# A change to a kernel

A Trainium2 kernel in raw Bass. Each change is traced through the code before it is run; then its result is given, and at the end why.

## The inputs

From the reference program:

~~~python
D_MODEL = 1024
BATCH = 1
SEQ = 512
DEPTH = 1
N_HEADS = 8
N_KV = 2
GQ = N_HEADS // N_KV
HD = 64
Q_WIDTH = N_HEADS * HD
KV_WIDTH = N_KV * HD
WINDOW = 128
BLK = 128
N_FGROUPS = 4
FG_DIM = 128
F_WIDTH = N_FGROUPS * FG_DIM
N_BUCKETS = 32
MAX_DIST = 128
D_FF = 2816
EPS = 1e-6
NEG = -1e30
IN_WIDTH = Q_WIDTH + 2 * KV_WIDTH + F_WIDTH + 2 * D_MODEL
kernel_name = "hybrid_window_gqa_fnet_gated_macaron"
_drawn_inputs = setup_inputs
def setup_inputs(seed: int = 0) -> dict:
    key = jax.random.key(seed)
    ks = jax.random.split(key, 20)
    f32 = jnp.float32
    def w(k, shape, fan_in):
        return jax.random.normal(k, shape, f32) * (fan_in ** -0.5)
    def gain(k, shape):
        return 1.0 + 0.02 * jax.random.normal(k, shape, f32)
    return {
        "x": jax.random.normal(ks[0], (BATCH, SEQ, D_MODEL), f32),
        "g_ffn1": gain(ks[1], (DEPTH, D_MODEL)),
        "w_up1": w(ks[2], (DEPTH, D_MODEL, 2 * D_FF), D_MODEL),
        "w_down1": w(ks[3], (DEPTH, D_FF, D_MODEL), D_FF),
        "g_mix": gain(ks[4], (DEPTH, D_MODEL)),
        "w_in": w(ks[5], (DEPTH, D_MODEL, IN_WIDTH), D_MODEL),
        "b_gate": 0.01 * jax.random.normal(ks[6], (DEPTH, 2 * D_MODEL), f32),
        "sink": 0.5 * jax.random.normal(ks[7], (DEPTH, N_HEADS), f32),
        "rel_bias": 0.5 * jax.random.normal(ks[8], (N_BUCKETS, N_HEADS), f32),
        "w_branch_a": w(ks[9], (DEPTH, Q_WIDTH, D_MODEL), Q_WIDTH),
        "w_branch_b": w(ks[10], (DEPTH, F_WIDTH, D_MODEL), F_WIDTH),
        "w_out": w(ks[11], (DEPTH, D_MODEL, D_MODEL), D_MODEL),
        "g_ffn2": gain(ks[12], (DEPTH, D_MODEL)),
        "w_up2": w(ks[13], (DEPTH, D_MODEL, 2 * D_FF), D_MODEL),
        "w_down2": w(ks[14], (DEPTH, D_FF, D_MODEL), D_FF),
        "g_final": gain(ks[15], (D_MODEL,)),
    }
def setup_inputs(seed=0):
    import zlib
    import numpy as np
    out = dict(_drawn_inputs(seed))
    spreads = {}
    factors = {'g_ffn1': 6.11,
     'g_mix': 7.208,
     'b_gate': 64.0,
     'sink': 8.0,
     'g_ffn2': 7.717,
     'g_final': 8.168}
    for name, (base, spread) in spreads.items():
        noise = np.random.default_rng([zlib.crc32(name.encode()), seed]).standard_normal(out[name].shape)
        drawn = base * np.exp(spread * noise) if base else spread * noise
        out[name] = __import__('jax').numpy.asarray(drawn.astype(out[name].dtype))
    for name, factor in factors.items():
        out[name] = (out[name] * factor).astype(out[name].dtype)
    return out
~~~

## The kernel

This version passes the check below. Parts that the changes do not touch are left out, as marked.

~~~python
from contextlib import ExitStack
import numpy as np
import concourse.bass as bass
from concourse import mybir
F32 = mybir.dt.float32
F32R = mybir.dt.float32r
ACT = mybir.ActivationFunctionType
ALU = mybir.AluOpType
P = 128
SEQ, D_MODEL, D_FF = 512, 1024, 2816
N_HEADS, N_KV, HD = 8, 2, 64
GQ = N_HEADS // N_KV
BLK = WINDOW = 128
N_BUCKETS, MAX_DIST = 32, 128
N_FGROUPS, FG_DIM = 4, 128
Q_WIDTH, KV_WIDTH, F_WIDTH = N_HEADS * HD, N_KV * HD, N_FGROUPS * FG_DIM
EPS, NEG = 1e-6, -1e30
DK = D_MODEL // P
FK = D_FF // P
# ... lines 20 to 28 stand in the diff
UP_GRANULES = 2 * DIRECT + SLOTS * PAIRS
G_UP = [0, None]
G_DOWN = [UP_GRANULES, None]
G_F = G_DOWN[0] + SLOTS * DK
# ... lines 33 to 37 left out
G_UP[1] = G_OUT + DK
G_DOWN[1] = G_UP[1] + UP_GRANULES
G_WIN = [g + 2 * DIRECT for g in G_UP]
G_END = G_DOWN[1] + SLOTS * DK
O_UP = [0, None]
O_DOWN = [2 * DIRECT, None]
# ... lines 44 to 49 left out
O_UP[1] = O_OUT + DK
O_DOWN[1] = O_UP[1] + 2 * DIRECT
NORM_FFN1, NORM_MIX, NORM_FFN2, NORM_FINAL = range(4)
B_SUM, B_RSTD = 4, 5
B_CH, B_POS = 4, 6
B_S = 4
B_PT, B_O = [2, 6], 3
# ... lines 57 to 67 stand in the diff
X_BANKS = 6
X_ORDER = [("h", 0), ("w", 0), ("h", 1), ("h", 2), ("x", 0), ("h", 3), ("h", 4), ("x", 1), ("h", 5),
           ("h", 6), ("s", 0), ("h", 7), ("x", 2), ("w", 1), ("x", 3), ("x", 4), ("s", 1), ("s", 2),
           ("s", 3), ("x", 5), ("x", 6), ("x", 7), ("w", 2), ("s", 4), ("s", 5), ("s", 6), ("s", 7),
           ("w", 3)]
NREL = 2 * WINDOW + 1
ROWS = 4 * DK + 2 * DK
# ... lines 75 to 133 left out
        return GQ
    return DK
def landed(g):
# ... lines 137 to 143 stand in the diff
def turn_index(u, b):
    return sum(len(window(v // N_KV)[0]) for v in range(u)) + b
def build(nc, io):
    x, out = io["x"], io["out"]
    w_up = [io["w_up1"][0].rearrange("(k p) n -> p k n", p=P), io["w_up2"][0].rearrange("(k p) n -> p k n", p=P)]
    w_down = [io["w_down1"][0].rearrange("(k p) n -> p k n", p=P), io["w_down2"][0].rearrange("(k p) n -> p k n", p=P)]
# ... lines 150 to 155 left out
    with ExitStack() as ctx:
# ... lines 157 to 167 left out
        consts, _, _ = place("consts", [P, ROWS], F32)
# ... lines 169 to 184 left out
        t_sum, _, _ = place("t_sum", [P, 8, HK, HALF], F32, h_at)
        t_lo, _, _ = place("t_lo", [P, 7, HK, HALF], F32R, h_at)
        raw, _, _ = place("raw", [P, SLOTS, DK, P], F32)
        w_hi, _, _ = place("w_hi", [P, SLOTS, DK, P], F32R)
        w_lo, _, _ = place("w_lo", [P, SLOTS, DK, P], F32R)
        rstd, _, _ = place("rstd", [P, SEQ], F32)
# ... lines 191 to 199 left out
        bias_row, br_at, _ = place("bias_row", [N_HEADS, SEQ], F32)
        assert br_at + SEQ * 4 == ua_at + 3 * SEQ * 4
        gate_t, up_t = [ga_t, gb_t], [ua_t, ub_t]
# ... lines 203 to 210 left out
        a_hi, act_at, a_size = place("a_hi", [P, FK * SEQ], F32R)
        a_lo, al_at, _ = place("a_lo", [P, FK * SEQ], F32R)
        a_t, _, _ = place("a_t", [P, FK * SEQ], F32, al_at)
# ... lines 214 to 255 left out
        banks = [ctx.enter_context(nc.psum_tensor(f"bank{i}", [P, SEQ], F32)) for i in range(8)]
        def sem(name):
            return ctx.enter_context(nc.semaphore(name))
        x_landed = [sem(f"x_landed{i}") for i in range(4)]
        gain_landed = sem("gain_landed")
# ... lines 261 to 266 stand in the diff
        sum_added, rinv_ready = sem("sum_added"), sem("rinv_ready")
        w_hi_ready, h_hi_ready, sq_ready = sem("w_hi_ready"), sem("h_hi_ready"), sem("sq_ready")
        silu_ready, a_hi_ready, gate_ready = sem("silu_ready"), sem("a_hi_ready"), sem("gate_ready")
        proj_hi_ready, tab_hi_ready, exp_ready = sem("proj_hi_ready"), sem("tab_hi_ready"), sem("exp_ready")
        pt_hi_ready, o_hi_ready, ab_hi_ready = sem("pt_hi_ready"), sem("o_hi_ready"), sem("ab_hi_ready")
        even_copied, y_hi_ready, m_hi_ready = sem("even_copied"), sem("y_hi_ready"), sem("m_hi_ready")
        last_squared, y_rows_ready, scaled_act = sem("last_squared"), sem("y_rows_ready"), sem("scaled_act")
        w_lo_ready, h_lo_ready, x_ready = sem("w_lo_ready"), sem("h_lo_ready"), sem("x_ready")
        out_read, product_ready, a_lo_ready = sem("out_read"), sem("product_ready"), sem("a_lo_ready")
        gain_ready, consts_ready, row_ready = sem("gain_ready"), sem("consts_ready"), sem("row_ready")
# ... lines 277 to 284 left out
        w_used, turned, bias_done = sem("w_used"), sem("turned"), sem("bias_done")
        gain_turned, consts_turned = sem("gain_turned"), sem("consts_turned")
# ... lines 287 to 291 left out
        normed, t_formed, t_hi_ready, t_lo_ready = sem("normed"), sem("t_formed"), sem("t_hi_ready"), sem("t_lo_ready")
        s13_ready, s2_ready, s4_ready = sem("s13_ready"), sem("s2_ready"), sem("s4_ready")
        p1_done, p1_ready, c11_done, c11_read = sem("p1_done"), sem("p1_ready"), sem("c11_done"), sem("c11_read")
        u2_ready, u3_ready, z_read, c12_ready = sem("u2_ready"), sem("u3_ready"), sem("z_read"), sem("c12_ready")
        gates_ready, win_ready = sem("gates_ready"), sem("win_ready")
        block = ctx.enter_context(nc.Block())
        def tile(t, m):
            if isinstance(m, int):
                return t[:, m * SEQ:(m + 1) * SEQ]
            return t[:, bass.ds(m * SEQ, SEQ)]
# ... lines 302 to 308 stand in the diff
            return ap.rearrange("p (b t) -> p b t", b=2)
        def x_bank(m):
# ... lines 311 to 321 left out
        def _(sp):
# ... lines 323 to 326 left out
            def up(r, it, j, n=0):
                g = G_UP[r] + j
                col = it * (2 * P) + (j // 2) * P + (j % 2) * D_FF
                cols = slice(col, col + P) if isinstance(it, int) else bass.ds(sp.snap(col), P)
                load(g, raw[:, g % SLOTS, :, :], w_up[r][:, :, cols], it, n)
            def window_loads(r, q, it=0):
                if q == 1:
                    sp.wait_ge(w_lo_ready, G_WIN[r])
                elif q:
                    sp.wait_ge(w_lo_ready, G_WIN[r] + window_count(q - 2, G1) + 1 + 2 * SLOTS * it)
                for a, group, at_, row in ((0, G0, 0, 0), (0, G1, 0, HK), (1, G1, HK, HK), (1, G3, HK, 0)):
                    col = (DIRECT + q) * P + a * D_FF + 2 * P * it
                    cols = slice(col, col + P) if isinstance(it, int) else bass.ds(sp.snap(col), P)
                    sp.dma_start(pair_raw[q % 2][:, pair_slot(r, group), at_:at_ + HK, :],
                                 w_up[r][:, row:row + HK, cols]).then_inc(pair_landed[q % 2], 16)
# ... lines 342 to 349 stand in the diff
                sp.dma_start(x_rows[:, :, c * w:(c + 1) * w], xv[:, :, c * w:(c + 1) * w]).then_inc(x_landed[c], 16)
                if c == 0:
                    up(0, 0, 0)
            for r in range(2):
# ... lines 354 to 367 left out
                if r == 1:
                    sp.wait_ge(w_used, G_UP[1])
                window_loads(r, 0)
                window_loads(r, 1)
                with sp.Fori(0, PAIRS // 2 - 1) as it:
                    window_loads(r, 2, it)
# ... lines 374 to 381 stand in the diff
                        down(r, m, j, SLOTS)
                if r == 1:
# ... lines 384 to 404 left out
                with sp.Fori(0, DK // 2) as pair:
                    for i in range(2):
                        g = G_A + 2 * i
                        cols = bass.ds(sp.snap(pair * (2 * P) + (gates_at + i * P)), P)
                        load(g, raw[:, g % SLOTS, :, :], w_in[:, :, cols], pair, SLOTS)
                        g = G_A + 2 * i + 1
                        cols = bass.ds(sp.snap(pair * (2 * P) + i * P), P)
# ... lines 412 to 418 left out
            for h in range(2):
                for c in range(2):
                    cols = slice(c * D_MODEL // 2, (c + 1) * D_MODEL // 2)
# ... lines 422 to 425 left out
            sp.wait_ge(out_stored, 16 * 2 * TB)
        @block.scalar
        def _(act):
            def copy(dst, src, scale=1.0):
                return nc.scalar.activation(dst, src, ACT.Copy, scale=scale)
            def split_hi(g, it=0, n=0):
                s, static = g % SLOTS, isinstance(it, int)
                nk = granule_tiles(g + n * it if static else g)
# ... lines 434 to 439 stand in the diff
                    act.wait_ge(a_second[at_a % SLOTS // 2], 16 * turn_ + 16)
                if g >= SLOTS:
                    act.wait_ge(w_used, g - SLOTS + 1 + n * it)
                copy(w_hi[:, s, 0:nk, :], raw[:, s, 0:nk, :]).then_inc(w_hi_ready, 1)
# ... lines 444 to 465 left out
            for piece in X_ORDER:
                if piece[0] == "h":
                    x_hi(piece[1])
                elif piece[0] == "s":
# ... lines 470 to 504 stand in the diff
                    act.dma_start(bias_rows[:, i * (P // 8):(i + 1) * (P // 8), :],
# ... lines 506 to 512 stand in the diff
            def group_hi(r, q, group, it=0):
                slot = pair_slot(r, group)
                nk = HK if group == G3 else DK
                if group == G0:
                    act.wait_ge(s2_ready, PAIRS * r + q + 1 + 2 * it)
                elif group == G1:
                    act.wait_ge(pair_landed[q % 2], 64 * (PAIRS // 2 * r + q // 2 + 1) + 64 * it)
                elif group == G2:
                    act.wait_ge(s13_ready, 2 * (PAIRS * r + q + 1) + 4 * it)
                else:
                    act.wait_ge(s4_ready, PAIRS * r + q + 1 + 2 * it)
                count = G_WIN[r] + window_count(q, group)
                act.wait_ge(w_used, count - SLOTS + 1 + (1 if q == 1 and group == G0 else 0) + 2 * SLOTS * it)
                copy(w_hi[:, slot, 0:nk, :], pair_raw[q % 2][:, slot, 0:nk, :]).then_inc(w_hi_ready, 1)
# ... lines 527 to 543 left out
            def pair_frame(r, q, it=0):
# ... lines 545 to 551 left out
                group_hi(r, q + 1, G1, it)
            def a_rounded(r, c):
                tiles = slice(2 * c * SEQ, (2 * c + 2) * SEQ)
# ... lines 555 to 561 stand in the diff
                    act.wait_ge(win_ready, PAIRS * r + 2 * c + 2 - DIRECT)
                else:
                    act.wait_ge(product_ready, DIRECT * r + 2 * c + 2)
                copy(a_hi[:, tiles], a_t[:, tiles]).then_inc(a_hi_ready, 1)
# ... lines 566 to 588 stand in the diff
                dst = y_rows[:, :, m * P:(m + 1) * P] if isinstance(m, int) else y_rows[:, :, bass.ds(m * P, P)]
                copy(dst, banks[6 + odd][:, :].rearrange("p (t d) -> p t d", t=TB)).then_inc(y_rows_ready, 1)
            def ffn_down(r, it, first=False, last=False, n=2 * SLOTS):
                for j in range(2):
# ... lines 593 to 601 left out
                    nrm = NORM_MIX if r == 0 else NORM_FINAL
                    square_free(nrm, m)
                    act.wait_ge(out_read, O_DOWN[r] + j + 1 + 2 * it)
                    residual(nrm, m, j, first and j == 0)
# ... lines 606 to 613 stand in the diff
                    pair_frame(r, 2, it)
                last_pair(r)
                if r == 0:
                    act.wait_ge(consts_ready, 1)
# ... lines 618 to 743 left out
        def _(dve):
            vec = nc.vector
            def split_lo(g, it=0, n=0):
                s = g % SLOTS
                nk = granule_tiles(g + n * it if isinstance(it, int) else g)
                dve.wait_ge(w_hi_ready, g + 1 + n * it)
                vec.tensor_tensor(w_lo[:, s, 0:nk, :], raw[:, s, 0:nk, :], w_hi[:, s, 0:nk, :].bitcast(F32),
                                  ALU.subtract).then_inc(w_lo_ready, 1)
            def lo(dst, full, hi):
                return vec.tensor_tensor(dst, full, hi.bitcast(F32), ALU.subtract)
            def new_h_lo(n, m):
                dve.wait_ge(h_hi_ready, m + (DK * n + 1))
                hi_t, lo_t = h_of(n)
                vec.scalar_tensor_tensor(out=tile(lo_t, m), in0=tile(xT, m), scalar=gain(n, m),
                                         in1=tile(hi_t, m).bitcast(F32), op0=ALU.mult,
# ... lines 759 to 768 stand in the diff
            def mean(n, blocks=(0, TB), nth=0):
                t0, t1 = blocks
                dve.wait_ge(sum_done, n + 1 + nth)
                vec.tensor_scalar(var[:, t0:t1], banks[B_SUM][:, 2 * t0:2 * t1:2], 1.0 / D_MODEL, EPS, ALU.mult,
                                  ALU.add).then_inc(var_ready, 1)
            dve.wait_ge(gain_turned, 1)
            vec.tensor_copy(consts[:, 0:DK], banks[0][:, 0:DK]).then_inc(gain_ready, 1)
            dve.wait_ge(gain_ready, 1)
            for piece in X_ORDER:
                m = piece[1]
                if piece[0] == "h":
                    dve.wait_ge(h_hi_ready, m + 1)
                    vec.scalar_tensor_tensor(out=tile(hf_lo, m), in0=banks[x_bank(m)][:, :], scalar=gain(NORM_FFN1, m),
                                             in1=tile(hf_hi, m).bitcast(F32), op0=ALU.mult,
                                             op1=ALU.subtract).then_inc(h_lo_ready, 1)
                elif piece[0] == "x":
# ... lines 785 to 842 stand in the diff
                a11, a22 = blk[:, pair_slot(r, G0), 0:HK, :], blk[:, pair_slot(r, G1), HK:DK, :]
                a21, s13 = blk[:, pair_slot(r, G3), HK:DK, :], blk[:, pair_slot(r, G2), :, :]
                dve.wait_ge(pair_landed[q % 2], 64 * (PAIRS // 2 * r + q // 2 + 1) + 64 * it)
                vec.tensor_tensor(s13[:, HK:DK, :], a11, a21, ALU.subtract).then_inc(s13_ready, 1)
                vec.tensor_tensor(s13[:, 0:HK, :], a21, a22, ALU.add).then_inc(s13_ready, 1)
            def group_lo(r, q, group, it=0):
                slot = pair_slot(r, group)
                nk = HK if group == G3 else DK
                if group == G1:
                    dve.wait_ge(s4_ready, PAIRS * r + q + 1 + 2 * it)
                dve.wait_ge(w_hi_ready, G_WIN[r] + window_count(q, group) + 1 + 2 * SLOTS * it)
                vec.tensor_tensor(w_lo[:, slot, 0:nk, :], pair_raw[q % 2][:, slot, 0:nk, :],
                                  w_hi[:, slot, 0:nk, :].bitcast(F32), ALU.subtract).then_inc(w_lo_ready, 1)
# ... lines 856 to 867 left out
            def c12(r, q, it=0):
                dve.wait_ge(u2_ready, PAIRS * r + q + 1 + 2 * it)
                dve.wait_ge(w_used, G_WIN[r] + window_count(q, G3) + 1 + 2 * SLOTS * it)
                vec.tensor_tensor(gate_t[q % 2][:, HALF:SEQ], banks[z_bank(r, q % 2)][:, HALF:SEQ], u2_t[:, q % 2, :],
                                  ALU.add).then_inc(c12_ready, 1)
            def swiglu(r, q, it=0):
# ... lines 874 to 876 left out
                vec.tensor_tensor(tile(a_t, DIRECT + q + 2 * it), gate_t[q % 2][:, :], up_t[q % 2][:, :],
                                  ALU.mult).then_inc(win_ready, 1)
# ... lines 879 to 886 stand in the diff
                    c12(r, q - 1, it)
                group_lo(r, q + 1, G0, it)
                group_lo(r, q, G3, it)
# ... lines 890 to 892 left out
            def a_rest(r, i):
                tiles = slice(2 * CONV[i] * SEQ, (2 * CONV[i] + 2) * SEQ)
                dve.wait_ge(a_hi_ready, len(CONV) * r + i + 1)
                lo(a_lo[:, tiles], a_t[:, tiles], a_hi[:, tiles]).then_inc(a_lo_ready, 1)
            def last_pair(r):
# ... lines 898 to 923 stand in the diff
            def ffn_down(r, it, last=False, n=2 * SLOTS):
                nrm = NORM_MIX if r == 0 else NORM_FINAL
                for j in range(2):
                    g, o, m = G_DOWN[r] + SLOTS * j, O_DOWN[r] + j, 2 * it + j
# ... lines 928 to 932 left out
                    dve.wait_ge(w_used, g + SLOTS + n * it)
                    residual(nrm, m, o, 0.5)
                    if nrm < NORM_FINAL:
                        dve.wait_ge(out_read, o + 1 + 2 * it)
# ... lines 937 to 944 stand in the diff
                    pair_frame(r, 2, it)
                last_pair(r)
# ... lines 947 to 1119 left out
        def _(pool):
# ... lines 1121 to 1128 left out
            for n in range(4):
# ... lines 1130 to 1134 left out
                for i in range(2 if n == NORM_FINAL else 1):
                    blocks = slice(2 * i, 2 * i + 2) if n == NORM_FINAL else slice(0, TB)
                    pool.wait_ge(var_ready, n + 1 + i)
                    nc.gpsimd.tensor_tensor(rinv[:, blocks], var[:, blocks], half[:, blocks],
# ... lines 1139 to 1151 stand in the diff
                        s2, s3 = blk[:, pair_slot(r, G0), HK:DK, :], blk[:, pair_slot(r, G2), HK:DK, :]
                        pool.wait_ge(s13_ready, 2 * (PAIRS * r + q) + 1)
                        nc.gpsimd.tensor_tensor(s2, a22, s3, ALU.subtract).then_inc(s2_ready, 1)
                        pool.wait_ge(s2_ready, PAIRS * r + q + 1)
                        nc.gpsimd.tensor_tensor(blk[:, pair_slot(r, G3), 0:HK, :], a12, s2,
                                                ALU.subtract).then_inc(s4_ready, 1)
        @block.tensor
        def _(pe):
# ... lines 1160 to 1168 left out
            def granule(g, out_ap, x_parts, first=True, last=True, it=0, n=0, tiles=None, x_ready_at=None, done=True,
                        by_tile=False,
                        between=None):
                s = g % SLOTS
                tiles = tiles if tiles is not None else range(granule_tiles(g))
                pe.wait_ge(w_hi_ready, g + 1 + n * it)
                for i, k in enumerate(tiles):
                    if between and by_tile:
                        between(k)
                    if x_ready_at:
                        x_ready_at(k)
                    xh, xl = x_parts(k)
                    nc.tensor.matmul(out_ap, w_hi[:, s, k, :], xh, start=first and i == 0, stop=False)
                    mm = nc.tensor.matmul(out_ap, w_hi[:, s, k, :], xl, start=False, stop=False)
                    if by_tile:
                        if i == 0:
                            pe.wait_ge(w_lo_ready, g + 1 + n * it)
                        mm = nc.tensor.matmul(out_ap, w_lo[:, s, k, :], xh, start=False,
                                              stop=last and i == len(tiles) - 1)
                if not by_tile:
                    if between:
                        between()
                    pe.wait_ge(w_lo_ready, g + 1 + n * it)
                for i, k in enumerate(() if by_tile else tiles):
                    mm = nc.tensor.matmul(out_ap, w_lo[:, s, k, :], x_parts(k)[0], start=False,
                                          stop=last and i == len(tiles) - 1)
                if done:
                    mm.then_inc(w_used, 1)
                return mm
# ... lines 1198 to 1246 left out
            def ffn_up(r, it, first=False, n=SLOTS):
                nrm = NORM_FFN1 if r == 0 else NORM_FFN2
                for j in range(SLOTS):
                    g, o = G_UP[r] + j, O_UP[r] + j
                    if not first or o - 3 > 0:
                        pe.wait_ge(out_read, o - 3 + n * it)
                    if first and r == 0 and j >= 2:
                        pe.wait_ge(x_ready, DK)
                    granule(g, banks[o % BANKS][:, :], hf_parts, it=it, n=n, by_tile=first and j == 0,
                            x_ready_at=h_ready(nrm) if first and j == 0 else None,
                            between=x_rest if first and r == j == 0 else
                            (lambda: spread_factors(nrm)) if first and j == 3 else None)
                    if first and j == 2:
                        sum_squares(nrm)
                        if r == 0:
                            other_constants()
            def product(r, q, it, group, at_, t, out_ap, first=True):
                slot, hi, lo_ = pair_slot(r, group), t_hi[:, t, :, :], t_lo[:, t, :, :]
# ... lines 1265 to 1272 stand in the diff
                    nc.tensor.matmul(out_ap, w_hi[:, slot, at_ + k, :], lo_[:, k, :], start=False, stop=False,
                                     skip_group_check=not first)
                pe.wait_ge(w_lo_ready, ready)
                for k in range(HK):
                    mm = nc.tensor.matmul(out_ap, w_lo[:, slot, at_ + k, :], hi[:, k, :], start=False, stop=k == HK - 1, skip_group_check=not first)
                return mm
            def last_product(r, q, it=0):
                pe.wait_ge(z_read, PAIRS * r + q + 1 + 2 * it)
                product(r, q, it, G3, 0, T_B22, banks[z_bank(r, q % 2)][:, HALF:SEQ], first=False).then_inc(w_used, 1)
            def pair_frame(r, q, it=0):
# ... lines 1283 to 1289 left out
                product(r, q, it, G0, HK, T_2, y_ap).then_inc(w_used, 1)
                if q:
                    last_product(r, q - 1, it)
                pe.wait_ge(p1_ready, PAIRS * r + q + 1 + 2 * it)
                product(r, q, it, G1, 0, T_B21, x_ap, first=False).then_inc(c11_done, 1)
# ... lines 1295 to 1307 stand in the diff
                    pe.wait_ge(y_rows_ready, m - 1)
                for t in range(TB):
                    mm = nc.tensor.transpose(banks[6 + odd][:, t * P:(t + 1) * P],
                                             gate_t[odd][:, t * P:(t + 1) * P], ident[:, :])
                mm.then_inc(y_turned, 1)
            def ffn_down(r, it, first=False, last=False, n=2 * SLOTS):
                for c in range(2):
                    if last and c == 1:
# ... lines 1316 to 1331 stand in the diff
            for r in range(2):
                ffn_up(r, 0, first=True)
                with pe.Fori(1, DIRECT // 2) as it:
# ... lines 1335 to 1480 left out
            def finish(h):
# ... lines 1482 to 1494 left out
                for t in (2 * h, 2 * h + 1):
                    mm = nc.tensor.transpose(banks[7][:, t * P:(t + 1) * P], gate_t[1][:, t * P:(t + 1) * P],
                                             ident[:, :])
                mm.then_inc(y_turned, 1)
# ... lines 1499 to 1507 stand in the diff
                    if j == SLOTS - 1:
                        mm.then_inc(last_done, 1)
# ... lines 1510 to 1516 left out
def kernel(**inputs):
# ... lines 1518 to 1523 left out
    for name, a in host.items():
        arrays[f"in_{name}_dram"] = a
        io[name] = nc.dram_tensor(f"in_{name}_dram", a.shape, mybir.dt.from_np(a.dtype), kind="ExternalInput").ap()
    io["out"] = nc.dram_tensor("out_dram", (1, SEQ, D_MODEL), F32, kind="ExternalOutput").ap()
# ... lines 1528 to 1530 left out
~~~

## The check

Each version is built for the chip and then run in the instruction-level simulator with its race detector on. The run must end, and the outputs must be finite and agree with the reference within bounds. A version can fail by a data race, a semaphore race, a deadlock, NaN or inf, wrong values, a read of memory that it has not written, or a refusal by the build. The simulator fills memory that was never written with NaN and refuses most reads of bytes that still belong to an earlier tile.

## Change 1, to the kernel above

~~~diff
--- before.py
+++ after.py
@@ -20,9 +20,9 @@
 TB = SEQ // P
 SLOTS = 4
 BANKS = 4
-DOWN_PARTS = [6, 6, 5, 5]
-DOWN_AT = [sum(DOWN_PARTS[:i]) for i in range(len(DOWN_PARTS))]
-assert sum(DOWN_PARTS) == FK and len(DOWN_PARTS) == SLOTS
+DOWN_TILES = [list(range(14, 20)), list(range(2, 8)), list(range(8, 14)), [20, 21, 0, 1]]
+DOWN_PARTS = [len(tiles) for tiles in DOWN_TILES]
+assert sorted(sum(DOWN_TILES, [])) == list(range(FK)) and len(DOWN_PARTS) == SLOTS
 DIRECT = 6
 PAIRS = FK - DIRECT
 assert DIRECT % 2 == 0 and PAIRS % 2 == 0
@@ -57,11 +57,12 @@
 B_B = [1, 0, 7]
 HALF = SEQ // 2
 T_B11, T_2, T_B21, T_4, T_1, T_3, T_B22, T_B12 = range(8)
-T_ORDER = [T_B11, T_1, T_2, T_B21, T_4, T_3, T_B22]
+T_HI_ORDER = [T_B11, T_1, T_B21, T_2, T_4, T_3, T_B22]
+T_LO_ORDER = [T_B11, T_2, T_B21, T_4, T_1, T_3, T_B22]
 HK = DK // 2
 G0, G1, G2, G3 = range(4)
 W_X, W_Y = [4, 5], [6, 7]
-CONV = [0, 1, 2, 3, 4, 5, 7, 8, 6, 9, 10]
+CONV = [7, 8, 9, 1, 2, 3, 4, 5, 6, 0, 10]
 NPOS = SEQ // 2 + 2
 CH_AT = TB * 2 * NPOS
 TABLE = CH_AT + 2 * FG_DIM
@@ -137,7 +138,7 @@
     return 16 * (g // SLOTS + 1 - PAIRS * sum(g >= down for down in G_DOWN))
 def window_count(q, group):
     if group == G3:
-        return SLOTS * (q + 1)
+        return SLOTS * (q + 1) - (q == PAIRS - 1)
     if group == G0:
         return SLOTS * q - 1 if q else 0
     return SLOTS * q + group
@@ -261,6 +262,7 @@
         rows_landed, buckets_landed, sink_landed = sem("rows_landed"), sem("buckets_landed"), sem("sink_landed")
         raw_landed = [sem(f"raw_landed{i}") for i in range(SLOTS)]
         q_second, a_second = [sem(f"q_second{i}") for i in range(GQ)], [sem(f"a_second{i}") for i in range(2)]
+        down_second = sem("down_second")
         bias_stored, bias_landed, tables_landed = sem("bias_stored"), sem("bias_landed"), sem("tables_landed")
         out_stored = sem("out_stored")
         ident_ready, fills_ready = sem("ident_ready"), sem("fills_ready")
@@ -302,7 +304,7 @@
         def h_of(n):
             return (h_hi, h_lo) if n == NORM_MIX else (hf_hi, hf_lo)
         def z_bank(r, p):
-            return (O_DOWN[r] + 2 + p) % BANKS
+            return (O_DOWN[r] + p) % BANKS
         def pair_slot(r, group):
             return (G_WIN[r] + group) % SLOTS
         def halves(ap):
@@ -342,8 +344,12 @@
             def down(r, m, j, n=0):
                 g = G_DOWN[r] + j
                 cols = slice(m * P, (m + 1) * P) if isinstance(m, int) else bass.ds(sp.snap(m * P), P)
-                k0, nk = DOWN_AT[j], DOWN_PARTS[j]
+                k0, nk = DOWN_TILES[j][0], DOWN_PARTS[j] if j < SLOTS - 1 else 2
                 load(g, raw[:, g % SLOTS, 0:nk, :], w_down[r][:, k0:k0 + nk, cols], m, n)
+                if j == SLOTS - 1:
+                    k1 = DOWN_TILES[j][2]
+                    cols = slice(m * P, (m + 1) * P) if isinstance(m, int) else bass.ds(sp.snap(m * P), P)
+                    sp.dma_start(raw[:, g % SLOTS, nk:2 * nk, :], w_down[r][:, k1:k1 + nk, cols]).then_inc(down_second, 16)
             xv = x[0].rearrange("(t p) d -> p t d", p=P)
             for c in range(4):
                 w = D_MODEL // 4
@@ -374,8 +380,6 @@
                     window_loads(r, 3, it)
                 sp.wait_ge(s4_ready, PAIRS * (r + 1))
                 for j in range(SLOTS):
-                    if j == SLOTS - 1:
-                        sp.wait_ge(w_lo_ready, G_DOWN[r] + 1)
                     down(r, 0, j)
                 with sp.Fori(1, DK) as m:
                     for j in range(SLOTS):
@@ -434,6 +438,9 @@
                 act.wait_ge(raw_landed[s], landed(g) + 4 * n * it)
                 if static and G_Q <= g + n * it < G_Q + GQ:
                     act.wait_ge(q_second[g + n * it - G_Q], 16)
+                for r, at_down in enumerate(G_DOWN):
+                    if at_down <= g < at_down + SLOTS * DK and g % SLOTS == SLOTS - 1:
+                        act.wait_ge(down_second, 16 * (DK * r + (g - at_down) // SLOTS + 1) + 16 * (n // SLOTS) * it)
                 at_a = g - G_A if not static or n == 0 else g + n * it - G_A
                 if 0 <= at_a < 2 * DK and at_a % 2:
                     turn_ = at_a // SLOTS + (0 if static else it)
@@ -470,35 +477,43 @@
                     x_square(piece[1])
                 elif piece[0] == "w":
                     split_hi(piece[1])
-            def ffn_up(r, it, n=SLOTS):
-                for j in range(2):
-                    g, o = G_UP[r] + 2 * j, O_UP[r] + 2 * j
-                    d = 2 * it + j if isinstance(it, int) else -1
-                    if d == DIRECT - 3:
-                        t_rounded(r, T_B11)
-                    elif d == DIRECT - 2:
-                        t_rounded(r, T_1)
-                        t_rounded(r, T_2)
-                    elif d == DIRECT - 1:
-                        t_rounded(r, T_B21)
-                        t_rounded(r, T_4)
-                    if d < DIRECT - 2:
-                        split_hi(g + SLOTS, it, n)
-                    elif d == DIRECT - 2:
-                        group_hi(r, 0, G0)
-                    else:
-                        group_hi(r, 0, G2)
-                    act.wait_ge(out_read, o + 1 + n * it)
-                    nc.scalar.activation(gate_t[j][:, :], gate_t[j][:, :], ACT.Silu).then_inc(silu_ready, 1)
-                    if d < DIRECT - 2:
-                        split_hi(g + 1 + SLOTS, it, n)
-                    elif d == DIRECT - 2:
-                        group_hi(r, 0, G1)
-                    if r == 0 and d >= 2:
-                        bias_pieces(2 * (d - 2), 2)
-                if d == DIRECT - 1:
-                    t_rounded(r, T_3)
-                    t_rounded(r, T_B22)
+            def direct_hi(r, j):
+                split_hi(G_UP[r] + j)
+            def silu(r, d):
+                act.wait_ge(out_read, O_UP[r] + 2 * d + 1)
+                nc.scalar.activation(gate_t[d % 2][:, :], gate_t[d % 2][:, :], ACT.Silu).then_inc(silu_ready, 1)
+            def direct_pairs(r):
+                for j in (4, 5, 6):
+                    direct_hi(r, j)
+                silu(r, 0)
+                silu(r, 1)
+                direct_hi(r, 7)
+                if r == 0:
+                    bias_pieces(0, 2)
+                t_rounded(r, T_B11)
+                direct_hi(r, 8)
+                t_rounded(r, T_1)
+                if r == 0:
+                    bias_pieces(2, 2)
+                t_rounded(r, T_B21)
+                direct_hi(r, 9)
+                t_rounded(r, T_2)
+                silu(r, 2)
+                if r == 0:
+                    bias_pieces(4, 2)
+                t_rounded(r, T_4)
+                direct_hi(r, 10)
+                t_rounded(r, T_3)
+                t_rounded(r, T_B22)
+                silu(r, 3)
+                direct_hi(r, 11)
+                if r == 0:
+                    bias_pieces(6, 2)
+                group_hi(r, 0, G0)
+                silu(r, 4)
+                group_hi(r, 0, G1)
+                group_hi(r, 0, G2)
+                silu(r, 5)
             def bias_pieces(piece, count):
                 act.wait_ge(row_ready, 1)
                 for i in range(piece, piece + count):
@@ -506,7 +521,7 @@
                                   bias_row[:, :].unsqueeze(1).broadcast_to([N_HEADS, P // 8, SEQ])
                                   ).then_inc(bias_stored, 16)
             def t_rounded(r, t):
-                act.wait_ge(normed, 2 * HK * (r + 1))
+                act.wait_ge(normed, 2 * HK * r + (HK if t in (T_B11, T_1) else 2 * HK))
                 if t in (T_1, T_2, T_4, T_3):
                     act.wait_ge(t_formed, 4 * r + 1 + [T_1, T_2, T_4, T_3].index(t))
                 copy(t_hi[:, t, :, :], t_sum[:, t, :, :]).then_inc(t_hi_ready, 1)
@@ -555,7 +570,7 @@
                 if c < 6:
                     act.wait_ge(w_used, G_WIN[r] + window_count(PAIRS - 1, [G0, G0, G1, G1, G2, G2][c]) + 1)
                 elif c == 6:
-                    act.wait_ge(w_used, G_DOWN[r] + 1)
+                    act.wait_ge(w_used, G_WIN[r] + window_count(PAIRS - 1, G3) + 1)
                 else:
                     act.wait_ge(w_lo_ready, G_WIN[r] + window_count(PAIRS - 2, G3) + 1)
                 if 2 * c + 1 >= DIRECT:
@@ -566,23 +581,25 @@
             def last_pair(r):
                 q, g = PAIRS - 1, G_DOWN[r]
                 group_hi(r, q, G2)
+                a_rounded(r, CONV[0])
                 first_product(r, q)
-                a_rounded(r, CONV[0])
-                split_hi(g)
+                a_rounded(r, CONV[1])
                 silu_c12(r, q - 1)
                 group_hi(r, q, G3)
-                a_rounded(r, CONV[1])
+                split_hi(g)
+                a_rounded(r, CONV[2])
+                a_rounded(r, CONV[3])
                 silu_c11(r, q)
-                a_rounded(r, CONV[2])
                 split_hi(g + 1)
-                a_rounded(r, CONV[3])
+                a_rounded(r, CONV[4])
+                a_rounded(r, CONV[5])
+                a_rounded(r, CONV[6])
                 split_hi(g + 2)
-                for i in (4, 5, 6):
+                for i in (7, 8):
                     a_rounded(r, CONV[i])
                 silu_c12(r, q)
-                act.wait_ge(w_used, g + 1)
                 split_hi(g + 3)
-                for i in (7, 8, 9, 10):
+                for i in (9, 10):
                     a_rounded(r, CONV[i])
             def turned_rows(m, odd):
                 act.wait_ge(y_turned, m + 1)
@@ -606,8 +623,7 @@
                     if ahead:
                         split_hi(g + SLOTS + 3, it, n)
             for r in range(2):
-                for it in range(DIRECT // 2):
-                    ffn_up(r, it)
+                direct_pairs(r)
                 pair_frame(r, 0)
                 with act.Fori(0, PAIRS // 2 - 1) as it:
                     pair_frame(r, 1, it)
@@ -759,10 +775,14 @@
                                          op1=ALU.subtract).then_inc(h_lo_ready, 1)
             def norm_factors(n):
                 mean(n)
+                diagonal(n)
+                factors(n)
+            def diagonal(n):
                 dve.wait_ge(rinv_ready, n + 1)
                 for t in range(TB):
                     last = vec.tensor_scalar(gb_t[:, t * P:(t + 1) * P], ident[:, :], rinv[:, t:t + 1], None, ALU.mult)
                 last.then_inc(diag_ready, 1)
+            def factors(n):
                 dve.wait_ge(rstd_done, n + 1)
                 vec.tensor_copy(rstd[:, :], banks[B_RSTD][:, :]).then_inc(rstd_ready, 1)
                 dve.wait_ge(rstd_ready, n + 1)
@@ -785,58 +805,97 @@
                     vec.tensor_copy(tile(xT, m), banks[x_bank(m)][:, :]).then_inc(x_ready, 1)
                 elif piece[0] == "w":
                     split_lo(m)
-            def ffn_up(r, it, n=SLOTS):
+            def direct_lo(r, j):
+                split_lo(G_UP[r] + j)
+            def gate(r, d):
+                dve.wait_ge(w_used, G_UP[r] + 2 * d + 1)
+                vec.tensor_tensor(gate_t[d % 2][:, :], banks[(O_UP[r] + 2 * d) % BANKS][:, :], rstd[:, :],
+                                  ALU.mult).then_inc(out_read, 1)
+            def up(r, d):
+                dve.wait_ge(w_used, G_UP[r] + 2 * d + 2)
+                vec.tensor_tensor(up_t[d % 2][:, :], banks[(O_UP[r] + 2 * d + 1) % BANKS][:, :], rstd[:, :],
+                                  ALU.mult).then_inc(out_read, 1)
+            def swish(r, d):
+                dve.wait_ge(out_read, O_UP[r] + 2 * d + 2)
+                dve.wait_ge(silu_ready, DIRECT * r + d + 1)
+                vec.tensor_tensor(tile(a_t, d), gate_t[d % 2][:, :], up_t[d % 2][:, :],
+                                  ALU.mult).then_inc(product_ready, 1)
+            def constants():
+                dve.wait_ge(consts_turned, 1)
+                vec.tensor_copy(consts[:, DK:ROWS], banks[6][:, 0:ROWS - DK]).then_inc(consts_ready, 1)
+                dve.wait_ge(fills_ready, 3)
+                dve.wait_ge(bias_done, 1)
+                vec.tensor_copy(bias_row[:, P - 1:P - 1 + NREL], banks[7][0:N_HEADS, 0:NREL]).then_inc(row_ready, 1)
+                dve.wait_ge(consts_ready, 1)
+            def direct_pairs(r):
                 nrm = NORM_FFN1 if r == 0 else NORM_FFN2
-                for j in range(2):
-                    g, o, d = G_UP[r] + 2 * j, O_UP[r] + 2 * j, 2 * it + j
-                    if d < DIRECT - 2:
-                        split_lo(g + SLOTS, it, n)
-                    elif d == DIRECT - 2:
-                        sums(r, 0)
-                        t_rest(r, T_B11)
-                        t_rest(r, T_1)
-                        group_lo(r, 0, G0)
-                    else:
-                        t_rest(r, T_B21)
-                        group_lo(r, 0, G2)
-                    if d == 0:
-                        norm_factors(nrm)
-                    dve.wait_ge(w_used, g + 1 + n * it)
-                    vec.tensor_tensor(gate_t[j][:, :], banks[o % BANKS][:, :], rstd[:, :], ALU.mult).then_inc(out_read, 1)
-                    if d < DIRECT - 2:
-                        split_lo(g + 1 + SLOTS, it, n)
-                    elif d == DIRECT - 2:
-                        group_lo(r, 0, G1)
-                    dve.wait_ge(w_used, g + 2 + n * it)
-                    vec.tensor_tensor(up_t[j][:, :], banks[(o + 1) % BANKS][:, :], rstd[:, :], ALU.mult).then_inc(out_read, 1)
-                    dve.wait_ge(out_read, o + 2 + n * it)
-                    dve.wait_ge(silu_ready, DIRECT * r + d + 1)
-                    vec.tensor_tensor(tile(a_t, d), gate_t[j][:, :], up_t[j][:, :], ALU.mult).then_inc(product_ready, 1)
-                    if r == 0 and d == 0:
-                        dve.wait_ge(consts_turned, 1)
-                        vec.tensor_copy(consts[:, DK:ROWS], banks[6][:, 0:ROWS - DK]).then_inc(consts_ready, 1)
-                        dve.wait_ge(fills_ready, 3)
-                        dve.wait_ge(bias_done, 1)
-                        vec.tensor_copy(bias_row[:, P - 1:P - 1 + NREL], banks[7][0:N_HEADS, 0:NREL]).then_inc(row_ready, 1)
-                        dve.wait_ge(consts_ready, 1)
-                    if d in (DIRECT - 5, DIRECT - 4):
-                        for i in range(HK):
-                            normed_h(nrm, i, d == DIRECT - 4)
-                    elif d == DIRECT - 2:
-                        t_rest(r, T_2)
-                    elif d == DIRECT - 1:
-                        t_rest(r, T_4)
-                        t_rest(r, T_3)
-                        t_rest(r, T_B22)
-            def normed_h(n, i, upper):
-                m = i + HK if upper else i
-                dst = t_sum[:, T_B21:T_B22 + 1:T_B22 - T_B21, i, :] if upper else t_sum[:, T_B11:T_B12 + 1:T_B12 - T_B11, i, :]
+                direct_lo(r, 4)
+                mean(nrm)
+                direct_lo(r, 5)
+                diagonal(nrm)
+                direct_lo(r, 6)
+                factors(nrm)
+                gate(r, 0)
+                up(r, 0)
+                gate(r, 1)
+                up(r, 1)
+                swish(r, 0)
+                if r == 0:
+                    constants()
+                for i in range(HK):
+                    normed_h(nrm, i)
+                swish(r, 1)
+                direct_lo(r, 7)
+                t_sums(r, T_1, T_B12, T_B11)
+                for i in range(HK, DK):
+                    normed_h(nrm, i)
+                direct_lo(r, 8)
+                t_sums(r, T_2, T_B22, T_1)
+                gate(r, 2)
+                up(r, 2)
+                t_sums(r, T_4, T_B21, T_2)
+                t_sums(r, T_3, T_B22, T_B12)
+                swish(r, 2)
+                t_rest(r, T_B11)
+                t_rest(r, T_2)
+                direct_lo(r, 9)
+                gate(r, 3)
+                t_rest(r, T_B21)
+                up(r, 3)
+                direct_lo(r, 10)
+                swish(r, 3)
+                t_rest(r, T_4)
+                t_rest(r, T_1)
+                direct_lo(r, 11)
+                sums(r, 0)
+                gate(r, 4)
+                t_rest(r, T_3)
+                group_lo(r, 0, G0)
+                up(r, 4)
+                swish(r, 4)
+                t_rest(r, T_B22)
+                group_lo(r, 0, G1)
+                gate(r, 5)
+                group_lo(r, 0, G2)
+                sums(r, 1)
+                up(r, 5)
+                swish(r, 5)
+            def t_sums(r, to, one, two):
+                nth = [T_1, T_2, T_4, T_3].index(to)
+                dve.wait_ge(normed, 2 * HK * r + (HK if to == T_1 else 2 * HK))
+                if nth in (1, 2):
+                    dve.wait_ge(t_formed, 4 * r + nth)
+                vec.tensor_tensor(t_sum[:, to, :, :], t_sum[:, one, :, :], t_sum[:, two, :, :],
+                                  ALU.subtract).then_inc(t_formed, 1)
+            def normed_h(n, m):
+                left, right = (T_B11, T_B12) if m < HK else (T_B21, T_B22)
+                dst = t_sum[:, left:right + 1:right - left, m % HK, :]
                 vec.scalar_tensor_tensor(out=dst, in0=halves(tile(xT, m)), scalar=gain(n, m), in1=halves(rstd[:, :]),
                                          op0=ALU.mult, op1=ALU.mult).then_inc(normed, 1)
             def t_rest(r, t):
                 users = {T_B11: 1, T_1: 2, T_2: 3, T_B21: 3, T_4: 3, T_3: 4, T_B22: 4}
                 dve.wait_ge(t_formed, 4 * r + users[t])
-                dve.wait_ge(t_hi_ready, len(T_ORDER) * r + T_ORDER.index(t) + 1)
+                dve.wait_ge(t_hi_ready, len(T_HI_ORDER) * r + T_HI_ORDER.index(t) + 1)
                 lo(t_lo[:, t, :, :], t_sum[:, t, :, :], t_hi[:, t, :, :]).then_inc(t_lo_ready, 1)
             def sums(r, q, it=0):
                 blk = pair_raw[q % 2]
@@ -879,8 +938,7 @@
             def pair_frame(r, q, it=0):
                 if q:
                     c2(r, q - 1, it)
-                sums(r, q + 1, it)
-                if q:
+                    sums(r, q + 1, it)
                     group_lo(r, q, G2, it)
                 u2(r, q, it)
                 if q:
@@ -898,26 +956,28 @@
                 q, g = PAIRS - 1, G_DOWN[r]
                 c2(r, q - 1)
                 group_lo(r, q, G2)
+                a_rest(r, 0)
                 u2(r, q)
-                a_rest(r, 0)
+                a_rest(r, 1)
                 c12(r, q - 1)
-                split_lo(g)
                 group_lo(r, q, G3)
                 swiglu(r, q - 1)
-                a_rest(r, 1)
+                split_lo(g)
                 a_rest(r, 2)
+                a_rest(r, 3)
                 split_lo(g + 1)
+                a_rest(r, 4)
                 c2(r, q)
-                a_rest(r, 3)
+                a_rest(r, 5)
+                a_rest(r, 6)
                 split_lo(g + 2)
-                a_rest(r, 4)
-                a_rest(r, 5)
+                a_rest(r, 7)
                 c12(r, q)
-                a_rest(r, 6)
+                a_rest(r, 8)
                 swiglu(r, q)
                 split_lo(g + 3)
-                for i in (7, 8, 9, 10):
-                    a_rest(r, i)
+                a_rest(r, 9)
+                a_rest(r, 10)
             def residual(n, m, o, scale, it=0, per=0):
                 vec.scalar_tensor_tensor(out=tile(xT, m), in0=banks[o % BANKS][:, :], scalar=scale, in1=tile(xT, m),
                                          op0=ALU.mult, op1=ALU.add).then_inc(out_read, 1)
@@ -937,8 +997,7 @@
                         new_h_lo(nrm, m)
                     split_lo(g + SLOTS + 3, it, n)
             for r in range(2):
-                for it in range(DIRECT // 2):
-                    ffn_up(r, it)
+                direct_pairs(r)
                 pair_frame(r, 0)
                 with dve.Fori(0, PAIRS // 2 - 1) as it:
                     pair_frame(r, 1, it)
@@ -1139,13 +1198,6 @@
                                             ALU.pow).then_inc(rinv_ready, 1)
                 if n in (NORM_FFN1, NORM_FFN2):
                     r = 0 if n == NORM_FFN1 else 1
-                    pool.wait_ge(normed, 2 * HK * (r + 1))
-                    for i, (to, one, two) in enumerate(((T_1, T_B12, T_B11), (T_2, T_B22, T_1), (T_4, T_B21, T_2),
-                                                        (T_3, T_B22, T_B12))):
-                        if i in (1, 2):
-                            pool.wait_ge(t_formed, 4 * r + i)
-                        nc.gpsimd.tensor_tensor(t_sum[:, to, :, :], t_sum[:, one, :, :], t_sum[:, two, :, :],
-                                                ALU.subtract).then_inc(t_formed, 1)
                     for q in range(PAIRS):
                         blk = pair_raw[q % 2]
                         a12, a22 = blk[:, pair_slot(r, G1), 0:HK, :], blk[:, pair_slot(r, G1), HK:DK, :]
@@ -1265,8 +1317,8 @@
                 ready = G_WIN[r] + window_count(q, group) + 1 + 2 * SLOTS * it
                 pe.wait_ge(w_hi_ready, ready)
                 if q <= 1 and isinstance(it, int):
-                    pe.wait_ge(t_hi_ready, len(T_ORDER) * r + T_ORDER.index(t) + 1)
-                    pe.wait_ge(t_lo_ready, len(T_ORDER) * r + T_ORDER.index(t) + 1)
+                    pe.wait_ge(t_hi_ready, len(T_HI_ORDER) * r + T_HI_ORDER.index(t) + 1)
+                    pe.wait_ge(t_lo_ready, len(T_LO_ORDER) * r + T_LO_ORDER.index(t) + 1)
                 for k in range(HK):
                     nc.tensor.matmul(out_ap, w_hi[:, slot, at_ + k, :], hi[:, k, :], start=first and k == 0, stop=False,
                                      skip_group_check=not first)
@@ -1295,13 +1347,13 @@
                 if q >= 2:
                     pe.wait_ge(c12_ready, PAIRS * r + q - 1 + 2 * it)
                 elif q == 0:
-                    pe.wait_ge(out_read, O_DOWN[r])
+                    pe.wait_ge(out_read, O_DOWN[r] - 2)
                 product(r, q, it, G1, HK, T_4, z[:, 0:HALF]).then_inc(w_used, 1)
                 product(r, q, it, G2, 0, T_1, z[:, HALF:SEQ])
                 pe.wait_ge(u2_ready, PAIRS * r + q + 1 + 2 * it)
                 product(r, q, it, G2, HK, T_3, y_ap, first=False).then_inc(w_used, 1)
-            def a_parts(at_):
-                return lambda k: (tile(a_hi, at_ + k), tile(a_lo, at_ + k))
+            def a_parts(tiles):
+                return lambda k: (tile(a_hi, tiles[k]), tile(a_lo, tiles[k]))
             def turn_rows(m, odd):
                 pe.wait_ge(h_hi_ready, m + (DK * NORM_FINAL + 1))
                 if not isinstance(m, int) or m >= 2:
@@ -1316,16 +1368,17 @@
                         break
                     o = O_DOWN[r] + c
                     pe.wait_ge(out_read, o - 1 + 2 * it)
+                    if first:
+                        if c == 0:
+                            last_product(r, PAIRS - 1)
+                        pe.wait_ge(c12_ready, PAIRS * (r + 1) - 1 + c)
                     for j in range(SLOTS):
                         g = G_DOWN[r] + SLOTS * c + j
                         if first and c == 0:
-                            if j == 1:
-                                last_product(r, PAIRS - 1)
-                            used = range(DOWN_AT[j] // 2, (DOWN_AT[j] + DOWN_PARTS[j] + 1) // 2)
-                            need = len(CONV) * r + 1 + max(CONV.index(i) for i in used)
+                            need = len(CONV) * r + 1 + max(CONV.index(i // 2) for i in DOWN_TILES[j])
                             pe.wait_ge(a_hi_ready, need)
                             pe.wait_ge(a_lo_ready, need)
-                        granule(g, banks[o % BANKS][:, :], a_parts(DOWN_AT[j]), first=j == 0, last=j == SLOTS - 1,
+                        granule(g, banks[o % BANKS][:, :], a_parts(DOWN_TILES[j]), first=j == 0, last=j == SLOTS - 1,
                                 it=it, n=n)
                         if r == 1 and j == 1 and not (first and c == 0):
                             turn_rows(2 * it + c - 1, 1 - c)
@@ -1499,9 +1552,8 @@
             pe.wait_ge(out_read, O_DOWN[1] + DK - 2)
             for h in range(2):
                 for j in range(SLOTS):
-                    at_ = DOWN_AT[j]
-                    def parts(k):
-                        cols = slice((at_ + k) * SEQ + h * HALF, (at_ + k) * SEQ + (h + 1) * HALF)
+                    def parts(k, tiles=DOWN_TILES[j]):
+                        cols = slice(tiles[k] * SEQ + h * HALF, tiles[k] * SEQ + (h + 1) * HALF)
                         return a_hi[:, cols], a_lo[:, cols]
                     mm = granule(G_END - SLOTS + j, banks[last_bank(h)][:, h * HALF:(h + 1) * HALF], parts,
                                  first=j == 0, last=j == SLOTS - 1, done=False)
~~~

### Trace

1. Hunks in order.
- `DOWN_TILES` replaces `DOWN_AT`. Parts become 6, 6, 6, 4.
- `T_ORDER` splits into `T_HI_ORDER` and `T_LO_ORDER`. `CONV` is reordered.
- `window_count(15, G3)` goes from 64 to 63.
- New semaphore `down_second`. `z_bank` moves from `+ 2 + p` to `+ p`.
- SP `down` issues a second DMA for granule 3. Its wait on `G_DOWN[r] + 1` is removed.
- ACT `split_hi` gains a wait on `down_second`.
- ACT and DVE direct stages are unrolled into `direct_pairs`. The T subtractions move from Pool to DVE.
- `a_rounded(6)` gets a new threshold, and `last_pair` is reordered on ACT and DVE.
- `sums(r, 1)` moves ahead of `pair_frame(0)`.
- PE gets new T waits, a new z wait, `a_parts` by list, `last_product` before the down loop, and list-indexed tiles in the closing loop after `finish`.

2. Tiles. The lists are 14..19, 2..7, 8..13 and [20, 21, 0, 1], which cover 22 tiles once. For j = 3, `nk` is 2: tiles 20, 21 go to raw 0:2 and tiles 0, 1 to raw 2:4. `tiles[k]` reads 20, 21, 0, 1, so weights and activations match.

3. Window order. `UP_GRANULES` = 12 + 64 = 76 and `G_WIN[0]` = 12, so `G_DOWN[0]` = `G_WIN` + 64. At q = 15 the splits are G1 61, G2 62, G3 63, then `split_hi(g)` at 64. PE's `last_product` precedes granule g, so `w_used` has the same order. Is w_hi slot 3 free for G3(15)? `group_hi` waits for only `G_WIN` + 60, while G3(14) is used at +61. ACT calls `silu_c12(r, q - 1)` first; its wait line is left out. DVE's `c12` needs `window_count(q, G3) + 1` = 61, so w_lo is closed by a printed line.

4. Is raw slot 3 overwritten too early now that the SP wait is gone? The old order split g before G3, hence the extra wait. G3 now has number 63, so a ring threshold of g - SLOTS + 1 = `G_DOWN[r]` covers it. The threshold line inside `load` is left out; no fault is shown.

5. Banks. `O_DOWN[0]` = 12, so z uses banks 0 and 1. At q = 0 PE waits for `out_read` 10, which covers o = 8 (bank 0) and o = 9 (bank 1). Down tile 0 writes bank 0 after `c12_ready` 15 (q = 14), and tile 1 writes bank 1 after 16 (q = 15). Closed by `pe.wait_ge(c12_ready, PAIRS * (r + 1) - 1 + c)`.

6. Direct stage, first trips. ACT hi 4, 5, 6 need `w_used` 1, 2, 3. DVE does lo 4, mean, lo 5, diagonal, lo 6, factors. The diagonal lives in `gb_t` = `gate_t[1]`, and `gate(r, 1)` overwrites it only after `rstd_done`. `gate` and `up` for pairs 0 and 1 need `w_used` 1..4, and their `out_read` counts follow 1..4. Silu 1 needs 3. No cycle.

7. T blocks. `normed` 4 releases T_B11 and T_1, and 8 the rest. `t_formed` goes T_1 1, T_2 2, T_4 3, T_3 4. `t_rest` order is B11, 2, B21, 4, 1, 3, B22, equal to `T_LO_ORDER`; `t_rounded` order is B11, 1, B21, 2, 4, 3, B22, equal to `T_HI_ORDER`. `t_lo` overlays `t_sum`: T_B21 waits for `t_formed` 3, after its last reader T_4, and T_3 and T_B22 wait for 4. The Pool block left with all its waits.

8. Direct stage, middle and end. Hi 9 needs `w_used` 6, silu 2 needs `out_read` 5, and hi 10 needs 7 used. Group G0 needs `w_used` 9, G1 10, G2 11; granule 10 needs only `out_read` 7. DVE's `group_lo(G2)` precedes `up(5)`, and ACT's G2 precedes silu 5. The windows for q = 1 need `w_lo_ready` 12, met by lo 11, so `sums(r, 1)` can run. No cycle.

9. `last_pair`. Granule 0 needs pieces 7, 8, 9 (index 2); granule 1 needs 1, 2, 3 (index 5); granule 2 needs 4, 5, 6 (index 8); granule 3 needs 10 and 0 (index 10). Piece 6 waits for G3(15) used at `G_WIN` + 64, which PE reaches before the down granules. Pieces 10 and 0 follow `silu_c12(r, q)`. Consistent.

10. `down_second`, ordinary trips. `last_pair` splits `G_DOWN[0]` + 3: 3 // 4 + 1 = 1, so 16. In `ffn_down` for r = 0, with base g = `G_DOWN[0]` + 4j, the argument is `G_DOWN[0]` + 4j + 7 and the threshold is 16 * (j + 2) + 32 * it. For it = 0, j = 0 that is 32, tile 1; for it = 1, j = 1 it is 80, tile 4; for it = 3, j = 0 it is 128, tile 7. Each of these equals the number of tiles loaded. The Trainium skill says only the full completion count shows that all data landed; these are full multiples of 16.

11. The last trip for r = 0: it = 3, j = 1. The granule split ahead is 76 + 4 + 7 + 24 = 111, which is `G_F` + 3 (`G_F` = 76 + 32 = 108). Does the new test recognise that it has left the down range? It reads `at_down <= g < at_down + SLOTS * DK` with base g = 87, not g + n * it. So 76 <= 87 < 108 and 87 % 4 == 3 hold. The threshold is 16 * (0 + 11 // 4 + 1) + 16 * 2 * 3 = 144.

12. Who supplies 144? `down` is called for m = 0 and for `Fori(1, DK)`: eight times, 128 in all for r = 0. The ninth increment comes from `down(1, 0, 3)`, behind `sp.wait_ge(s4_ready, PAIRS * (r + 1))` with r = 1. That needs the second feed-forward, which needs ACT past this wait. SP cannot supply it early.

13. Is the call made? DVE's `split_lo(g + SLOTS + 3, it, n)` stands under no condition in the printed lines. ACT's is under `if ahead`, whose definition is left out, as is the final call. PE's `if last and c == 1: break` fits only r = 1, because r = 0 must compute its eighth tile. `split_hi` and `split_lo` size a static granule by `g + n * it`, as a crossing from 4 or 6 tiles to another range needs. A dynamic trip with the same base would form the same 144. Only an `ahead` that is false there for r = 0 would avoid it.

14. Weighing. The T orders, z banks, window numbering and direct stage close where their lines are printed. The fault is the `down_second` wait keyed to the base index: at the crossing from the first down projection to `G_F`, ACT would wait for 144 with 128 ever supplied, on every schedule. PE, DVE and SP then stall behind ACT. The remaining doubt is the hidden `ahead`. The forecast is a deadlock.

Verdict before the run: it deadlocks (chance of passing: 30 in 100).

### Result

The version deadlocked.

~~~text
DeadlockException: Deadlock detected!
simulate(): machine quiescent with 19 timeline(s) still parked — deadlock:
  core 0 I-1085: parked on SemWait { wait: SyncWait { sync_type: semaphore, id: 118, ant_name: Some("down_second"), wait_mode: sem_ge_imm, wait_value: Some(144), wait_reg: None }, receive_overhead_ns: 4 }
  core 0 I-2420: parked on SemWait { wait: SyncWait { sync_type: semaphore, id: 127, ant_name: Some("w_hi_ready"), wait_mode: sem_ge_imm, wait_value: Some(112), wait_reg: None }, receive_overhead_ns: 7 }
  core 0 I-313: parked on SemWait { wait: SyncWait { sync_type: semaphore, id: 145, ant_name: Some("w_lo_ready"), wait_mode: sem_ge_imm, wait_value: Some(112), wait_reg: None }, receive_overhead_ns: 0 }
  core 0 I-3540: parked on SemWait { wait: SyncWait { sync_type: semaphore, id: 154, ant_name: Some("var_ready"), wait_mode: sem_ge_imm, wait_value: Some(2), wait_reg: None }, receive_overhead_ns: 35 }
[cut]
~~~

## Trying a fix

Steps 11 and 12 found this fault: `I-1085` waits for `down_second` at 144, and the other shown waits for `w_hi_ready` and `w_lo_ready` stand at 112, granule 111 plus one. The message is cut. The range test needs the effective granule on static trips.

~~~diff
--- before.py
+++ after.py
@@ -439,7 +439,9 @@
                 if static and G_Q <= g + n * it < G_Q + GQ:
                     act.wait_ge(q_second[g + n * it - G_Q], 16)
+                now = g + n * it if static else g
                 for r, at_down in enumerate(G_DOWN):
-                    if at_down <= g < at_down + SLOTS * DK and g % SLOTS == SLOTS - 1:
-                        act.wait_ge(down_second, 16 * (DK * r + (g - at_down) // SLOTS + 1) + 16 * (n // SLOTS) * it)
+                    if at_down <= now < at_down + SLOTS * DK and (now - at_down) % SLOTS == SLOTS - 1:
+                        act.wait_ge(down_second, 16 * (DK * r + (now - at_down) // SLOTS + 1) +
+                                    (0 if static else 16 * (n // SLOTS) * it))
                 at_a = g - G_A if not static or n == 0 else g + n * it - G_A
                 if 0 <= at_a < 2 * DK and at_a % 2:
~~~

Granule 111 now lies outside 76 to 107, so the wait for 144 is not built. Granule 107 keeps 128, dynamic trips keep their counts, and the last tile of the second projection waits for 256, which sixteen loads supply. The patch adds no new wait in 76 to 107. The remaining risk is a second fault in the stretch after the first down projection, which the deadlock kept from running: the second direct stage and `finish`. Most of the change already ran once for r = 0, so a pass is likely. Chance of passing: 80 in 100.

The patched version passed the check.

The run confirms the cause: with the test on `now`, the program ends and its outputs agree; it was not run on a chip. The patch cures the fault and gives up nothing of the change, since in the two down ranges each tile keeps a wait for the same count. Taking the remainder from `at_down` was not tested apart from the range test. For `G_DOWN[1]` it equals `g % SLOTS == SLOTS - 1` only if that base is a multiple of 4, which rests on left-out lines.

## Why change 1 failed

The rule, from the code: a wait value must be reachable by increments that do not depend on what the waiter does after that wait. Before the change `split_hi` had no `down_second` wait: one load filled each down granule, and the wait on `raw_landed` covered it. The failing program would hang a chip too (not run), as the Trainium skill's page on debugging hangs says of unsatisfiable semaphore waits.

The trace in hindsight. Steps 11 and 12 decided it, and both hold. Step 13 rested on the left-out definition of `ahead`; the message settles that the call is made for `r` = 0. Step 3's w_hi slot leaned on a left-out wait in `silu_c12`, and step 4's raw slot on the left-out body of `load`. The pass of the patched version, which differs only in `split_hi`, shows that neither is a fault in the simulator.

To carry over. When a wait is added to a helper that is called with a base index plus a trip offset, evaluate its range test with the full index on the last trip, where the look-ahead crosses into the next range, and compare the value with the total increments available by then.
